# A change to a kernel

A Trainium2 kernel in Tile. Each change is traced through the code before it is run; then its result is given, and at the end why.

## The inputs

From the reference program:

~~~python
D_MODEL = 1024
BATCH = 1
SEQ = 2048
DEPTH = 1
MIX_WIDTH = 2 * D_MODEL
CHUNK = 128
GMLP_WIDTH = MIX_WIDTH // 2
GMLP_HEADS = 8
GMLP_HEAD_DIM = GMLP_WIDTH // GMLP_HEADS
SSD_WIDTH = MIX_WIDTH - GMLP_WIDTH
SSD_HEAD_DIM = 64
SSD_HEADS = SSD_WIDTH // SSD_HEAD_DIM
SSD_GROUPS = 4
HEADS_PER_GROUP = SSD_HEADS // SSD_GROUPS
D_STATE = 128
CONV_WIDTH = 4
CONV_DIM = SSD_WIDTH + 2 * SSD_GROUPS * D_STATE
IN_COLS = 3 * GMLP_WIDTH + SSD_WIDTH + CONV_DIM + SSD_HEADS
SPLITS = (GMLP_WIDTH, 2 * GMLP_WIDTH, 3 * GMLP_WIDTH,
          3 * GMLP_WIDTH + SSD_WIDTH, 3 * GMLP_WIDTH + SSD_WIDTH + CONV_DIM)
EPS = 1e-6
DT_MIN = 1e-3
DT_MAX = 1e-1
kernel_name = "hymba_gmlp_ssd_hybrid"
_first_inputs = setup_inputs
_narrow_inputs = setup_inputs
~~~

The reference program's inputs, by name, type and shape:

~~~text
x: float32 [1, 2048, 1024]
pre_norm_w: float32 [1, 1024]
w_in: float32 [1, 1024, 6160]
gmlp_v_norm_w: float32 [1, 1024]
gmlp_v_norm_b: float32 [1, 1024]
gmlp_ws: float32 [1, 8, 128, 128]
gmlp_bs: float32 [1, 8, 128]
gmlp_norm_w: float32 [1, 1024]
conv_w: float32 [1, 4, 2048]
conv_b: float32 [1, 2048]
dt_bias: float32 [1, 16]
a_log: float32 [1, 16]
d_skip: float32 [1, 16]
ssd_norm_w: float32 [1, 1024]
w_out: float32 [1, 2048, 1024]
post_norm_w: float32 [1, 1024]
~~~

## The kernel

This version passes the check below.

~~~python
from contextlib import ExitStack, nullcontext
import concourse.bass as bass
import concourse.tile as tile
from concourse import mybir
from concourse.masks import make_identity, make_upper_triangular
from concourse._compat import with_exitstack
F32 = mybir.dt.float32
F32R = mybir.dt.float32r
AF = mybir.ActivationFunctionType
ALU = mybir.AluOpType
PSUM = bass.MemoryType.PSUM
DRAM = bass.MemoryType.DRAM
P = 128
T = 512
NB = 4
NT = T // P
DM = 1024
KT = DM // P
NH = 16
NG = 4
HG = NH // NG
HD = 64
GC = HG * HD
WC = 512
EPS = 1e-6
RUN = 1.36
SPACE = 2.5
BEHIND = 5.4
LOOK_A = 2
LOOK_B = 3
PAIRS = ((0, 2), (1, 3))
PRODS = ("P1", "P2", "P6", "P7", "P5", "P3", "P4")
PLAIN_A = {"P1": (0, 0), "P2": (0, 1), "P4": (1, 1)}
PLAIN_B = {"P1": (0, 0), "P2": (1, 0), "P3": (1, 1)}
SETS = (("P1", "P2"), ("P6", "P7"), ("P4",), ("P5", "P3"))
ONES = tuple((m,) for m in ("P1", "P7", "P2", "P6", "P4", "P5", "P3"))
@with_exitstack
def hybrid_kernel(ctx: ExitStack, tc: tile.TileContext, x, x_t, pre_w, w_u, w_o, w_dt,
                  v_w, v_b, ws_t, bs_t, gn_w, conv_w, conv_b, dt_bias, a_log, d_skip, sn_w,
                  post_w, out):
    nc = tc.nc
    const = ctx.enter_context(tc.tile_pool(name="const", bufs=1))
    apool = ctx.enter_context(tc.tile_pool(name="apool", bufs=3))
    bpool = ctx.enter_context(tc.tile_pool(name="bpool", bufs=5))
    rpool = ctx.enter_context(tc.tile_pool(name="rpool", bufs=7))
    gpool = ctx.enter_context(tc.tile_pool(name="gpool", bufs=32))
    qpool = ctx.enter_context(tc.tile_pool(name="qpool", bufs=22))
    sm = ctx.enter_context(tc.tile_pool(name="sm", bufs=2))
    pj = ctx.enter_context(tc.tile_pool(name="pj", bufs=5, space=PSUM))
    ps = ctx.enter_context(tc.tile_pool(name="ps", bufs=3, space=PSUM))
    dram = ctx.enter_context(tc.tile_pool(name="dram", bufs=1, space=DRAM))
    def bank(name):
        return ps.tile([P, T], F32, name=name, tag="ps")
    def gfull(name):
        return gpool.tile([P, 3 + T], F32, name=name, tag="g")
    def gt(name):
        return gfull(name)[:, 0:T]
    def qt(name):
        return qpool.tile([P, GC], F32, name=name, tag="q")
    def rt(name):
        return rpool.tile([P, 2, T], F32, name=name, tag="r")
    hd = [[dram.tile([P, 2, T], F32, name=f"hd{b}_{j}") for j in range(4)] for b in range(NB)]
    a_d = [{(m, j): dram.tile([P, 2, 2, T], F32, name=f"as{p}{m}{j}") for m in PRODS for j in range(2)
            } for p in range(2)]
    s_d = {(p, m, j): dram.tile([P, 2, T], F32, name=f"s{p}{m}{j}") for p in range(2) for m in ("S2", "S3")
           for j in range(4)}
    t3_d = [dram.tile([P, 2, T], F32, name=f"t3{j}") for j in range(4)]
    t_d = {(u, j): dram.tile([P, 2, T], F32, name=f"t{u}{j}") for u in range(7) for j in range(2 if u < 6 else 4)}
    zs_d = [dram.tile([NT, P, DM], F32, name=f"zs{b}") for b in range(NB)]
    v_d = [dram.tile([NT, P, DM], F32, name=f"vd{b}") for b in range(NB)]
    raw_d = [[dram.tile([P, NB * T], F32, name=f"raw{g}_{i}") for i in range(4)] for g in range(NG)]
    y_d = [[dram.tile([P, 2, T], F32, name=f"yd{b}_{j}") for j in range(8)] for b in range(NB)]
    o_d = [[dram.tile([NT, P, WC], F32, name=f"od{b}_{n}") for n in range(2)] for b in range(NB)]
    ident = const.tile([P, P], F32, name="ident")
    make_identity(nc, ident)
    tri = const.tile([P, P], F32, name="tri")
    make_upper_triangular(nc, tri[:, :])
    ones = const.tile([P, P], F32, name="ones")
    nc.vector.memset(ones, 1.0)
    mhalf = const.tile([P, 8], F32, name="mhalf")
    nc.vector.memset(mhalf, -0.5)
    state = [const.tile([P, GC], F32, name=f"state{g % 2}") for g in range(2)]
    pre_c = const.tile([P, KT], F32, name="pre_c")
    y_c = const.tile([P, 16], F32, name="y_c")
    cw = const.tile([P, 16, 4], F32, name="cw")
    cb = const.tile([P, 16], F32, name="cb")
    hvec = const.tile([P, 3, NH], F32, name="hvec")
    na = const.tile([P, NH], F32, name="na")
    wdt = const.tile([P, KT, NH], F32, name="wdt")
    wsT = const.tile([P, 8, P], F32, name="wsT")
    SB = const.tile([P, 8, P], F32, name="SB")
    def setup():
        nc.sync.dma_start(out=cw, in_=conv_w)
        nc.sync.dma_start(out=cb, in_=conv_b)
        yield 60
        nc.sync.dma_start(out=y_c[:, 0:8], in_=gn_w)
        nc.sync.dma_start(out=y_c[:, 8:16], in_=sn_w)
        nc.sync.dma_start(out=wsT, in_=ws_t)
        nc.sync.dma_start(out=SB, in_=v_b.partition_broadcast(P).rearrange("p (h d) -> p h d", h=8))
        bsT = sm.tile([P, 8], F32, name="bsT", bufs=1)
        nc.sync.dma_start(out=bsT, in_=bs_t)
        yield 20
        nc.gpsimd.tensor_tensor(wsT, wsT, tri[:, :].unsqueeze(1).broadcast_to([P, 8, P]), ALU.mult)
        yield 30
        rs_ps = bank("rs_ps")
        for h in range(8):
            nc.tensor.matmul(rs_ps[:, h * 2:h * 2 + 2], lhsT=wsT[:, h, :], rhs=ones[:, 0:2], start=True, stop=True)
        rsum = sm.tile([P, 16], F32, name="rsum", bufs=1)
        nc.vector.tensor_copy(rsum, rs_ps[:, 0:16])
        for h in range(8):
            nc.vector.tensor_scalar(SB[:, h, :], SB[:, h, :], rsum[:, 2 * h:2 * h + 1], bsT[:, h:h + 1],
                                    ALU.mult, ALU.add)
    row_w = {}
    def row_weights(src):
        t = const.tile([P, DM], F32, name="row_w")
        nc.sync.dma_start(out=t, in_=src.partition_broadcast(P))
        return t
    def load(pieces):
        res = []
        for src in pieces:
            t = rt("r")
            nc.sync.dma_start(out=t, in_=src)
            res.append(t)
        return res
    def split(pool, name, t):
        w = pool.tile([P, 2, 2, T], F32R, name=name)
        nc.scalar.activation(w[:, :, 0, :], t, AF.Copy)
        nc.vector.tensor_tensor(w[:, :, 1, :], t, w[:, :, 0, :], ALU.subtract)
        return w
    def mm3(dst, a_hi, a_lo, b_hi, b_lo, first, last):
        nc.tensor.matmul(dst, lhsT=a_hi, rhs=b_hi, start=first, stop=False, skip_group_check=True)
        nc.tensor.matmul(dst, lhsT=a_hi, rhs=b_lo, start=False, stop=False, skip_group_check=True)
        return nc.tensor.matmul(dst, lhsT=a_lo, rhs=b_hi, start=False, stop=last, skip_group_check=True)
    def rsqrt_mean(ss, n, inv, name):
        ms = sm.tile([P, n], F32, name=name + "_ms")
        nc.vector.tensor_scalar(ms, ss, inv, EPS, ALU.mult, ALU.add)
        r = sm.tile([P, n], F32, name=name + "_r")
        nc.gpsimd.tensor_tensor(r, ms, mhalf[:, 0:n], ALU.pow)
        return r
    def rsqrt_mean2(ss, n, inv, name):
        tot = sm.tile([P, n], F32, name=name + "_tot")
        nc.vector.tensor_tensor(tot, ss[:, :, 0], ss[:, :, 1], ALU.add)
        return rsqrt_mean(tot, n, inv, name)
    junk = const.tile([P, WC], mybir.dt.bfloat16, name="junk")
    def sumsq(dst, src, n):
        nc.scalar.activation(junk[:, 0:n], src, AF.Square, accum_out=dst)
    tasks = []
    now = [0.0]
    last = [-9.0]
    step_end = []
    def advance(task):
        with tc.issue_after(step_end[0]) if step_end else nullcontext():
            d = next(task[1], None)
        if d is None:
            tasks.remove(task)
        else:
            task[0] = now[0] + d
    def spawn(gen, delay=0):
        task = [now[0] + delay, gen]
        tasks.append(task)
        if delay == 0:
            advance(task)
        return task
    def run_out(task):
        while task in tasks:
            advance(task)
    def run_tasks():
        due = [t for t in tasks if t[0] <= now[0]]
        if due and now[0] >= last[0] + (SPACE if len(due) == 1 else RUN):
            last[0] = now[0]
            for t in sorted(due, key=lambda t: t[0])[0:1 + len(due) // 4]:
                advance(t)
    stores = []
    def store(dst, src, then=None):
        stores.append((now[0] + BEHIND, dst, src, then))
    def flush(until):
        while stores and stores[0][0] <= until:
            _, dst, src, then = stores.pop(0)
            nc.sync.dma_start(out=dst, in_=src)
            if then:
                then()
    kept = {}
    def prep(b):
        xs = []
        for j in range(4):
            if b:
                halves = [gt("x") for _ in range(2)]
            else:
                t = rt("x")
                halves = [t[:, kk, :] for kk in range(2)]
            for kk in range(2):
                nc.sync.dma_start(out=halves[kk], in_=x_t[b, j, :, kk, :])
            xs += halves
        if b == 0:
            for i, v in enumerate((dt_bias, a_log, d_skip)):
                nc.sync.dma_start(out=hvec[:, i, :], in_=v.partition_broadcast(P))
        else:
            yield 4
        ssp = bank("ss_ps")
        for k in range(KT):
            sq = gt("sq")
            nc.scalar.activation(sq, xs[k], AF.Square)
            for c in range(NT):
                nc.tensor.matmul(ssp[:, 2 * c:2 * c + 2], lhsT=sq[:, c * P:(c + 1) * P], rhs=ones[:, 0:2],
                                 start=k == 0 and c == 0, stop=k == KT - 1 and c == NT - 1, skip_group_check=True)
            if b and k % 4 == 3:
                yield 0
        r = rsqrt_mean(ssp[:, 0:2 * NT].rearrange("p (c i) -> p c i", i=2)[:, :, 0], NT, 1.0 / DM, "x")
        dg = gt("dg").rearrange("p (c n) -> p c n", c=NT)
        nc.vector.tensor_tensor(dg, ident[:, :].unsqueeze(1).broadcast_to([P, NT, P]),
                                r[:, :].unsqueeze(2).broadcast_to([P, NT, P]), ALU.mult)
        if b:
            yield 0
        else:
            nc.scalar.activation(na, hvec[:, 1, :], AF.Exp)
            nc.vector.tensor_scalar(na, na, -1.0, None, ALU.mult)
        rp = bank("r_ps")
        nc.tensor.matmul(rp, lhsT=ones, rhs=dg.rearrange("p c n -> p (c n)"), start=True, stop=True)
        rb = gt("rb")
        nc.vector.tensor_copy(rb, rp)
        dtp = bank("dt_ps")
        for j in range(4):
            for kk in range(2):
                k = 2 * j + kk
                nc.vector.scalar_tensor_tensor(xs[k], xs[k], pre_c[:, k:k + 1], rb, ALU.mult, ALU.mult)
                nc.sync.dma_start(out=hd[b][j][:, kk, :], in_=xs[k])
            if b < 2:
                kept[b, j] = xs[2 * j:2 * j + 2]
            for kk in range(2):
                k = 2 * j + kk
                for c in range(NT):
                    nc.tensor.matmul(dtp[:, c * NH:(c + 1) * NH], lhsT=xs[k][:, c * P:(c + 1) * P], rhs=wdt[:, k, :],
                                     start=k == 0 and c == 0, stop=k == KT - 1 and c == NT - 1, skip_group_check=True)
            if b:
                yield 0
        d = sm.tile([P, NG, NT, HG], F32, name=f"dt{b}", bufs=1)
        bias = hvec[:, 0, :].rearrange("p (g h) -> p g h", g=NG)
        for c in range(NT):
            nc.vector.tensor_tensor(d[:, :, c, :], dtp[:, c * NH:(c + 1) * NH].rearrange("p (g h) -> p g h", g=NG),
                                    bias, ALU.add)
        spawn(dt_chain(b, d), 20)
    dts = {}
    def dt_chain(b, d):
        shp = [P, NG, NT, HG]
        v1 = sm.tile(shp, F32, name="dt_v1", bufs=1)
        v2 = sm.tile(shp, F32, name="dt_v2", bufs=1)
        v3 = sm.tile(shp, F32, name="dt_v3", bufs=1)
        nc.scalar.activation(v1, d, AF.Abs)
        nc.scalar.activation(v1, v1, AF.Exp, scale=-1.0)
        nc.vector.tensor_scalar(v2, v1, 2.0, None, ALU.add)
        nc.vector.reciprocal(v2, v2)
        nc.vector.tensor_tensor(v1, v1, v2, ALU.mult)
        nc.vector.tensor_tensor(v2, v1, v1, ALU.mult)
        nc.vector.tensor_scalar(v3, v2, 1.0 / 17, None, ALU.mult)
        for n in (15, 13, 11, 9, 7, 5, 3):
            nc.vector.scalar_tensor_tensor(v3, v3, 1.0 / n, v2, ALU.add, ALU.mult)
        nc.vector.scalar_tensor_tensor(v3, v3, 1.0, v1, ALU.add, ALU.mult)
        nc.vector.tensor_scalar(v3, v3, 2.0, None, ALU.mult)
        nc.vector.scalar_tensor_tensor(d, d, 0.0, v3, ALU.max, ALU.add)
        da = v1
        na_v = na[:, :].rearrange("p (g h) -> p g h", g=NG)
        for c in range(NT):
            nc.vector.tensor_tensor(da[:, :, c, :], d[:, :, c, :], na_v, ALU.mult)
        yield 9
        n64 = NG * NT * HG
        cps = bank("cs_ps")
        da_f = da[:, :, :, :].rearrange("p g c h -> p (g c h)")
        nc.tensor.matmul(cps[:, 0:n64], lhsT=tri, rhs=da_f, start=True, stop=True)
        nc.tensor.matmul(cps[:, n64:2 * n64], lhsT=ones, rhs=da_f, start=True, stop=True)
        cs = sm.tile([P, n64], F32, name=f"cs{b}", bufs=1)
        nc.vector.tensor_copy(cs, cps[:, 0:n64])
        rest = sm.tile([P, n64], F32, name="rest", bufs=1)
        nc.vector.tensor_tensor(rest, cps[:, n64:2 * n64], cs, ALU.subtract)
        ex = sm.tile([P, 2, n64], F32, name=f"ex{b}", bufs=1)
        nc.scalar.activation(ex[:, :, :].rearrange("p a n -> p (a n)"), cps[:, 0:2 * n64], AF.Exp)
        nc.scalar.activation(rest, rest, AF.Exp)
        dte = sm.tile(shp, F32, name=f"dte{b}", bufs=1)
        nc.vector.tensor_tensor(dte, d, rest[:, :].rearrange("p (g c h) -> p g c h", g=NG, c=NT), ALU.mult)
        yield 0
        tps = bank("cst_ps")
        nc.tensor.transpose(out=tps[0:n64, 0:P], in_=cs, identity=ident)
        rows = qt("rows")[0:n64, 0:P]
        nc.vector.tensor_copy(rows, tps[0:n64, 0:P])
        scr = dram.tile([n64, P], F32, name=f"scr{b}")
        nc.sync.dma_start(out=scr, in_=rows)
        dts[b] = dict(dt=d, dte=dte, cs=cs, ex=ex, scr=scr)
    def hv(t, g, c):
        return t[:, g, c, :].unsqueeze(2).broadcast_to([P, HG, HD])
    def ev(t, i, g, c):
        o = (g * NT + c) * HG
        return t[:, i, o:o + HG].unsqueeze(2).broadcast_to([P, HG, HD])
    def h4(ap):
        return ap.rearrange("p (h d) -> p h d", h=HG)
    raw_in = set()
    zs_in = set()
    class Ssd:
        def __init__(self, b, g):
            self.b, self.g, self.d = b, g, dts.get(b)
            self.raw, self.cv, self.E, self.zs, self.ops, self.xtok, self.y = {}, {}, {}, {}, {}, {}, {}
        def load_raw(self, i):
            b, g = self.b, self.g
            raw = self.raw[i] = gfull("cv_raw")
            if b:
                nc.sync.dma_start(out=raw, in_=raw_d[g][i][:, b * T - 3:(b + 1) * T])
            else:
                nc.vector.memset(raw[:, 0:3], 0.0)
                nc.sync.dma_start(out=raw[:, 3:3 + T], in_=raw_d[g][i][:, 0:T])
        def conv(self, i):
            g = self.g
            ti = (2 * g, 2 * g + 1, 8 + g, 12 + g)[i]
            raw = self.raw.pop(i)
            cv = self.cv[i] = gt("cv_out")
            nc.scalar.activation(cv, raw[:, 0:T], AF.Identity, scale=cw[:, ti, 0:1], bias=cb[:, ti:ti + 1])
            for j in range(1, 4):
                nc.vector.scalar_tensor_tensor(cv, raw[:, j:j + T], cw[:, ti, j:j + 1], cv, ALU.mult, ALU.add)
        def silus(self):
            for i in range(4):
                nc.scalar.activation(self.cv[i], self.cv[i], AF.Silu)
        def load_e(self, c):
            o = (self.g * NT + c) * HG
            E = self.E[c] = gt("E").rearrange("p (h l) -> p h l", h=HG)
            nc.sync.dma_start(out=E, in_=dts[self.b]["scr"][o:o + HG, :].rearrange("h l -> (h l)").partition_broadcast(P)
                              .rearrange("p (h l) -> p h l", h=HG))
        def decay(self, c):
            o = (self.g * NT + c) * HG
            E = self.E[c]
            for h in range(HG):
                nc.scalar.activation(E[:, h, :], E[:, h, :], AF.Relu, scale=-1.0,
                                     bias=dts[self.b]["cs"][:, o + h:o + h + 1])
        def exps(self):
            for c in range(NT):
                nc.scalar.activation(self.E[c], self.E[c], AF.Exp, scale=-1.0)
        def load_z(self, c):
            z = self.zs[c] = qt("zs")
            nc.sync.dma_start(out=z, in_=zs_d[self.b][c, :, self.g * GC:(self.g + 1) * GC])
        def tok_x(self, half):
            tp = bank("xt_tp")
            for i in range(2):
                for cc in range(2):
                    c = 2 * half + cc
                    nc.tensor.transpose(out=tp[:, cc * GC + i * P:cc * GC + (i + 1) * P],
                                        in_=self.cv[i][:, c * P:(c + 1) * P], identity=ident)
            xt = gt("xtok")
            nc.scalar.activation(xt, tp, AF.Copy)
            for cc in range(2):
                self.xtok[2 * half + cc] = xt[:, cc * GC:(cc + 1) * GC]
        def tok_b(self):
            bT, cT = self.cv[2], self.cv[3]
            self.btok = gt("btok")
            tp = bank("bt_tp")
            for c in range(NT):
                nc.tensor.transpose(out=tp[:, c * P:(c + 1) * P], in_=bT[:, c * P:(c + 1) * P], identity=ident)
            nc.scalar.activation(self.btok, tp, AF.Copy)
            cbp = bank("cb_ps")
            for c in range(NT):
                cs = slice(c * P, (c + 1) * P)
                nc.tensor.matmul(cbp[:, cs], lhsT=bT[:, cs], rhs=cT[:, cs], start=True, stop=True)
            self.cbm = gt("cbm").rearrange("p (c n) -> p c n", c=NT)
            nc.vector.tensor_tensor(self.cbm, cbp[:, :].rearrange("p (c n) -> p c n", c=NT),
                                    tri[:, :].unsqueeze(1).broadcast_to([P, NT, P]), ALU.mult)
            self.ss = sm.tile([P, NT], F32, name="s_ss")
        def operands(self, c):
            g, d = self.g, dts[self.b]
            E = self.E[c]
            nc.vector.tensor_tensor(E, E, self.cbm[:, c, :].unsqueeze(1).broadcast_to([P, HG, P]), ALU.mult)
            xc = h4(self.xtok[c])
            xdt = qt("xdt")
            nc.vector.tensor_tensor(h4(xdt[:, :]), xc, hv(d["dt"], g, c), ALU.mult)
            xde = qt("xde")
            nc.gpsimd.tensor_tensor(h4(xde[:, :]), xc, hv(d["dte"], g, c), ALU.mult)
            dsk = hvec[:, 2, g * HG:(g + 1) * HG].unsqueeze(2).broadcast_to([P, HG, HD])
            nc.gpsimd.tensor_tensor(xc, xc, dsk, ALU.mult)
            self.ops[c] = xdt, xde
        def chunk(self, c):
            b, g, d, cT, st = self.b, self.g, dts[self.b], self.cv[3], state[self.g % 2]
            xdt, xde = self.ops.pop(c)
            E = self.E.pop(c)
            first = b == 0 and c == 0
            yps = bank("y_ps")
            for h in range(HG):
                nc.tensor.matmul(yps[:, h * HD:(h + 1) * HD], lhsT=E[:, h, :], rhs=xdt[:, h * HD:(h + 1) * HD],
                                 start=True, stop=True)
            if not first:
                nc.tensor.matmul(yps[:, GC:2 * GC], lhsT=cT[:, c * P:(c + 1) * P], rhs=st, start=True, stop=True)
            sps = bank("st_ps")
            nc.tensor.matmul(sps[:, 0:GC], lhsT=self.btok[:, c * P:(c + 1) * P], rhs=xde, start=True, stop=True)
            if first:
                nc.vector.tensor_copy(st, sps[:, 0:GC])
            else:
                nc.gpsimd.tensor_tensor(h4(st[:, :]), h4(st[:, :]), ev(d["ex"], 1, g, c), ALU.mult)
                nc.vector.tensor_tensor(st, st, sps[:, 0:GC], ALU.add)
            y = self.y[c] = qt("y")
            nc.vector.tensor_tensor(y, yps[:, 0:GC], self.xtok.pop(c), ALU.add)
            if not first:
                yo = qt("yo")
                nc.vector.tensor_tensor(h4(yo[:, :]), h4(yps[:, GC:2 * GC]), ev(d["ex"], 0, g, c), ALU.mult)
                nc.gpsimd.tensor_tensor(y, y, yo, ALU.add)
            nc.gpsimd.tensor_tensor(y, y, self.zs.pop(c), ALU.mult)
            sumsq(self.ss[:, c:c + 1], y, GC)
        def norm(self):
            r = rsqrt_mean(self.ss, NT, 1.0 / GC, "s")
            for c in range(NT):
                nc.scalar.activation(self.y[c], self.y[c], AF.Copy, scale=r[:, c:c + 1])
            self.out = y_tiles(self.b, self.y, 4 + self.g)
    def ssd_stream():
        order = [(b, 2 * u + n) for u in range(2) for n in range(2) for b in range(NB)]
        def ready(b, g):
            return all((bb, g) in raw_in for bb in range(b + 1))
        cur, prev = Ssd(*order[0]), None
        for i in range(4):
            cur.load_raw(i)
            if i % 2:
                yield 5
                cur.conv(i - 1)
                yield 0
                cur.conv(i)
                yield 0
        cur.silus()
        for n in range(len(order) + 1):
            nxt = Ssd(*order[n + 1]) if n + 1 < len(order) else None
            if nxt:
                while not ready(nxt.b, nxt.g):
                    yield 5
            if cur:
                while (cur.b, cur.g // 2) not in zs_in:
                    yield 5
                for c in range(NT):
                    cur.load_e(c)
                cur.tok_x(0)
                yield 0
                cur.tok_x(1)
            yield 0
            if cur:
                cur.tok_b()
                cur.decay(0)
                cur.decay(1)
                yield 0
            if not cur:
                yield 8
                for _ in prev.out:
                    yield 0
                return
            if nxt:
                nxt.load_raw(0)
            cur.load_z(0)
            cur.decay(2)
            cur.decay(3)
            yield 0
            cur.exps()
            cur.load_z(1)
            yield 0
            cur.operands(0)
            yield 0
            for c in range(NT):
                if nxt:
                    nxt.conv(c)
                    if c + 1 < NT:
                        nxt.load_raw(c + 1)
                if prev and c < 2:
                    next(prev.out, None)
                yield 0
                if c + 1 < NT:
                    cur.operands(c + 1)
                cur.chunk(c)
                if c + 2 < NT:
                    cur.load_z(c + 2)
                yield 0
            if nxt:
                nxt.silus()
            cur.norm()
            yield 0
            prev, cur = cur, nxt
    y_in = set()
    def y_tiles(b, yg, j):
        for i in range(2):
            if i:
                yield 0
            tp = bank("y_tp")
            for c in range(NT):
                nc.tensor.transpose(out=tp[:, c * P:(c + 1) * P], in_=yg[c][:, i * P:(i + 1) * P], identity=ident)
            yT = gt("yT")
            nc.scalar.activation(yT, tp, AF.Copy, scale=y_c[:, 2 * j + i:2 * j + i + 1])
            store(y_d[b][j][:, i, :], yT, lambda i=i: y_in.add((b, j, i)))
    v_mv = {}
    vst = [sm.tile([P, NT, 2, 6], F32, name=f"v_st{b}", bufs=1) for b in range(NB)]
    def v_stats(b):
        mv = sm.tile([P, NT, 2], F32, name=f"v_mv{b}", bufs=1)
        for c in range(NT):
            nc.vector.bn_aggr(mv[:, c, :], vst[b][:, c, :, :])
        ms = sm.tile([P, NT], F32, name="v_ms")
        nc.vector.tensor_scalar(ms, mv[:, :, 1], 1.0, EPS, ALU.mult, ALU.add)
        r = sm.tile([P, NT], F32, name=f"v_r{b}", bufs=1)
        nc.gpsimd.tensor_tensor(r, ms, mhalf[:, 0:NT], ALU.pow)
        v_mv[b] = mv, r
        yield 0
    gate = {}
    def spatial(b, hp):
        cols = slice(hp * GC, (hp + 1) * GC)
        mv, r = v_mv[b]
        v = []
        for c in range(NT):
            vc = qt("v")
            nc.sync.dma_start(out=vc, in_=v_d[b][c, :, cols])
            v.append(vc)
        yield 6
        for vc, c in zip(v, range(NT)):
            nc.vector.scalar_tensor_tensor(vc, vc, mv[:, c, 0:1], row_w["v"][:, cols], ALU.subtract, ALU.mult)
            nc.scalar.activation(vc, vc, AF.Copy, scale=r[:, c:c + 1])
        yield 8
        yg = []
        for half in range(2):
            sps = bank("s_ps")
            for cc in range(2):
                c = 2 * half + cc
                for i in range(2):
                    h = 2 * hp + i
                    nc.tensor.matmul(sps[:, cc * 256 + i * P:cc * 256 + (i + 1) * P], lhsT=wsT[:, h, :],
                                     rhs=v[c][:, i * P:(i + 1) * P], start=True, stop=True)
            for cc in range(2):
                y = qt("y")
                nc.vector.tensor_tensor(y, sps[:, cc * 256:(cc + 1) * 256],
                                        SB[:, 2 * hp:2 * hp + 2, :].rearrange("p h d -> p (h d)"), ALU.add)
                yg.append(y)
            if half == 0:
                yield 0
        gate[b, hp] = yg
    spatial_task = {}
    g_ss = {}
    def gate_in(b, hp, c, t):
        if c == 0:
            run_out(spatial_task[b, hp])
            g_ss[b, hp] = sm.tile([P, NT, 2], F32, name="g_ss")
        y, ss = gate[b, hp][c], g_ss[b, hp]
        nc.vector.tensor_tensor(y, y, t[:, 0:GC], ALU.mult)
        sg = qt("sg")
        nc.scalar.activation(sg, t[:, GC:2 * GC], AF.Silu)
        nc.gpsimd.tensor_tensor(y, y, sg, ALU.mult)
        for i in range(2):
            sumsq(ss[:, c, i:i + 1], y[:, i * P:(i + 1) * P], P)
        if c == NT - 1:
            spawn(gate_out(b, hp), 4)
    def gate_out(b, hp):
        yg, ss = gate[b, hp], g_ss[b, hp]
        r = rsqrt_mean(ss[:, :, :].rearrange("p c i -> p (c i)"), NT * 2, 1.0 / P, "g")
        for c in range(NT):
            for i in range(2):
                nc.scalar.activation(yg[c][:, i * P:(i + 1) * P], yg[c][:, i * P:(i + 1) * P], AF.Copy,
                                     scale=r[:, 2 * c + i:2 * c + i + 1])
        yield 14
        yield from y_tiles(b, yg, hp)
    def stage(t, in_psum, func=AF.Copy):
        if not in_psum and func == AF.Copy:
            return t
        s = gt("stage")
        nc.scalar.activation(s, t, func)
        return s
    def use_z(u):
        def f(b, n, c, t, in_psum):
            s = stage(t, in_psum, AF.Silu)
            store(zs_d[b][c, :, n * WC:(n + 1) * WC], s, lambda: c == NT - 1 and zs_in.add((b, n)))
        return f
    def use_xbc(u):
        def f(b, n, i, t, in_psum):
            g = 2 * u + n
            store(raw_d[g][i][:, b * T:(b + 1) * T], stage(t, in_psum), lambda: i == 3 and raw_in.add((b, g)))
        return f
    def use_v(u):
        done = {}
        def f(b, n, c, t, in_psum):
            s = stage(t, in_psum)
            nc.vector.bn_stats(vst[b][:, c, n, :], s)
            store(v_d[b][c, :, n * WC:(n + 1) * WC], s)
            done[b] = done.get(b, 0) + 1
            if done[b] == 2 * NT:
                spawn(v_stats(b))
        return f
    def use_uz(u):
        def f(b, n, c, t, in_psum):
            gate_in(b, 2 * u + n, c, t)
        return f
    oss = {}
    first_half = {}
    def use_o(u):
        def f(b, n, c, t, in_psum):
            if b not in oss:
                oss[b] = sm.tile([P, NT, 2], F32, name=f"o_ss{b}", bufs=1)
            ss = oss[b]
            sumsq(ss[:, c, n:n + 1], t, WC)
            nc.vector.tensor_tensor(t, t, row_w["post"][:, n * WC:(n + 1) * WC], ALU.mult)
            if (b, c) not in first_half:
                first_half[b, c] = n
                store(o_d[b][n][c], t)
                return
            r = rsqrt_mean2(ss[:, c:c + 1, :], 1, 1.0 / DM, "o")
            rows = slice((b * NT + c) * P, (b * NT + c + 1) * P)
            xr, other = waiting.pop((b, c))
            for m, o in ((1 - n, other), (n, t)):
                h = slice(m * WC, (m + 1) * WC)
                nc.vector.scalar_tensor_tensor(xr[m], o, r, xr[m], ALU.mult, ALU.add)
                store(out[rows, h], xr[m])
        return f
    waiting = {}
    def bring(b, c):
        rows = slice((b * NT + c) * P, (b * NT + c + 1) * P)
        n = first_half[b, c]
        other = gt("other")
        nc.sync.dma_start(out=other, in_=o_d[b][n][c])
        xr = [gt("xres") for _ in range(2)]
        for m in range(2):
            nc.sync.dma_start(out=xr[m], in_=x[rows, m * WC:(m + 1) * WC])
        waiting[b, c] = xr, other
    UNITS = [(use_xbc(0), True, SETS, 2), (use_z(0), False, SETS, 2), (use_xbc(1), True, SETS, 2),
             (use_v(0), False, SETS, 2), (use_uz(0), False, SETS, 2), (use_uz(1), False, SETS, 2),
             (use_o(0), False, ONES, 4)]
    def a_piece(u, p, m, k, j):
        b = PAIRS[p][m]
        if u < 6:
            return hd[b][2 * k + j]
        assert all((b, (0 if k else 4) + j, i) in y_in for i in range(2))
        return y_d[b][(0 if k else 4) + j]
    s2_in, s3_in = {}, {}
    def make_a(u, p, name, j):
        piece = lambda m, k: a_piece(u, p, m, k, j)
        tt = nc.vector.tensor_tensor
        if u == 0 and name in ("P1", "P2"):
            yield
            b, i = PAIRS[p][0], 2 * PLAIN_A[name][1] + j
            while (b, i) not in kept:
                advance(preps[b])
            w = apool.tile([P, 2, 2, T], F32R, name="a")
            for kk, h in enumerate(kept.pop((b, i))):
                nc.scalar.activation(w[:, kk, 0, :], h, AF.Copy)
                nc.vector.tensor_tensor(w[:, kk, 1, :], h, w[:, kk, 0, :], ALU.subtract)
            yield w
            return
        if name in PLAIN_A and not 1 < u < 6:
            t, = load([piece(*PLAIN_A[name])])
            yield
            w = split(apool, "a", t)
            if u == 1:
                store(a_d[p][name, j], w[:, :, :, :].bitcast(F32))
            yield w
            return
        if 0 < u < 6:
            yield
            w = apool.tile([P, 2, 2, T], F32R, name="a")
            nc.sync.dma_start(out=w[:, :, :, :].bitcast(F32), in_=a_d[p][name, j][:, :, :, :])
            yield w
            return
        if u == 0:
            yield
        if name == "P6":
            if u == 0:
                t, q, r = load([piece(0, 0), piece(1, 0), piece(1, 1)])
                tt(t, t, q, ALU.subtract)
                s3_in[p, j] = t
                tt(r, r, t, ALU.subtract)
                s2 = s2_in[p, j] = [gt("s2") for _ in range(2)]
                for kk in range(2):
                    nc.gpsimd.tensor_copy(s2[kk], r[:, kk, :])
                t = r
            else:
                q, t = load([piece(1, 1), s_d[p, "S3", j]])
                yield
                tt(t, q, t, ALU.subtract)
                store(s_d[p, "S2", j], t)
        elif name == "P7":
            if u == 0:
                t = s3_in.pop((p, j))
            else:
                t, q = load([piece(0, 0), piece(1, 0)])
                yield
                tt(t, t, q, ALU.subtract)
                store(s_d[p, "S3", j], t)
        elif name == "P5":
            t, q = load([piece(1, 0), piece(1, 1)])
            if u:
                yield
            tt(t, t, q, ALU.add)
        elif u == 0:
            t, = load([piece(0, 1)])
            s2 = s2_in.pop((p, j))
            for kk in range(2):
                tt(t[:, kk, :], t[:, kk, :], s2[kk], ALU.subtract)
        else:
            t, q = load([piece(0, 1), s_d[p, "S2", j]])
            yield
            tt(t, t, q, ALU.subtract)
        w = split(apool, "a", t)
        if u == 0:
            store(a_d[p][name, j], w[:, :, :, :].bitcast(F32))
        yield w
    t3 = {}
    def make_b(u, name, j):
        piece = lambda k, n: w_u[u, k, n, j] if u < 6 else w_o[k, n, j]
        tt = nc.vector.tensor_tensor
        if name in PLAIN_B:
            t, = load([piece(*PLAIN_B[name])])
            yield
        elif name == "P6":
            if u < 6:
                q, t, r = load([piece(0, 1), piece(1, 1), piece(0, 0)])
                yield
                tt(t, t, q, ALU.subtract)
                t3[u, j] = t
            else:
                t, r = load([t3_d[j], piece(0, 0)])
                yield
            tt(r, t, r, ALU.add)
            store(t_d[u, j], r)
            t = r
        elif name == "P7":
            if u < 6:
                yield
                t = t3.pop((u, j))
            else:
                t, q = load([piece(1, 1), piece(0, 1)])
                yield
                tt(t, t, q, ALU.subtract)
                store(t3_d[j], t)
        elif name == "P5":
            t, q = load([piece(0, 1), piece(0, 0)])
            yield
            tt(t, t, q, ALU.subtract)
        else:
            t, q = load([piece(1, 0), t_d[u, j]])
            yield
            tt(t, t, q, ALU.subtract)
        yield split(bpool, "b", t)
    steps = []
    for u, (_, _, sets, nj) in enumerate(UNITS):
        for st in sets:
            for p in range(2):
                for name in st:
                    for j in range(nj):
                        steps.append((u, p, name, j, name == st[0] and j == 0, name == st[-1] and j == nj - 1))
    made_a, made_b = {}, {}
    looked = [0, 0, 0, 0]
    def look_ahead(i):
        def upto(w, n, do):
            while looked[w] < len(steps) and looked[w] <= n:
                do(looked[w], *steps[looked[w]][:4])
                looked[w] += 1
        def load_a(n, u, p, name, j):
            made_a[n] = make_a(u, p, name, j)
            next(made_a[n])
        def load_b(n, u, p, name, j):
            if p == 0:
                made_b[u, name, j] = make_b(u, name, j)
                next(made_b[u, name, j])
        def do_a(n, u, p, name, j):
            made_a[n] = next(made_a[n])
        def do_b(n, u, p, name, j):
            if p == 0:
                made_b[u, name, j] = next(made_b[u, name, j])
        if i == 0:
            upto(0, 0, load_a)
            upto(1, 0, load_b)
        upto(2, i + LOOK_A, lambda *a: (load_a(*a) if looked[0] <= a[0] else None, do_a(*a),
                                        looked.__setitem__(0, max(looked[0], a[0] + 1))))
        upto(3, i + LOOK_B, lambda *a: (load_b(*a) if looked[1] <= a[0] else None, do_b(*a),
                                        looked.__setitem__(1, max(looked[1], a[0] + 1))))
        upto(0, i + LOOK_A + 1, load_a)
        upto(1, i + LOOK_B + 1, load_b)
    live = {}
    def after(u, p, name, c, acc):
        use, _, sets, _ = UNITS[u]
        m1, m2 = PAIRS[p]
        alone = len(sets) == len(PRODS)
        t = live.setdefault((u, p, c), {})
        tt = nc.vector.tensor_tensor
        if name == "P1":
            t["1"] = gt("p1")
            nc.scalar.activation(t["1"], acc, AF.Copy)
        elif name == "P2":
            if alone:
                o = gt("c11")
                tt(o, t["1"], acc, ALU.add)
                use(m1, 0, c, o, False)
            else:
                use(m1, 0, c, acc, True)
        elif name == "P6":
            if alone:
                t["2"] = t["1"]
                tt(t["3"], t["3"], acc, ALU.add)
            else:
                t["2"] = gt("u2")
            tt(t["2"], t["1"], acc, ALU.add)
        elif name == "P7":
            t["3"] = gt("u3") if alone else t["1"]
            tt(t["3"], t["1"], acc, ALU.add)
        elif name == "P5":
            o = t["3"]
            tt(o, t["3"], acc, ALU.add)
            if alone:
                tt(t["2"], t["2"], acc, ALU.add)
            use(m2, 1, c, o, False)
        elif name == "P3":
            tt(t["2"], t["2"], acc, ALU.add)
            use(m1, 1, c, t["2"], False)
        else:
            o = gt("c21")
            tt(o, t["3"], acc, ALU.add)
            use(m2, 0, c, o, False)
    WANTED = ((0, 0, 3), (1, 0, 7), (2, 0, 17), (3, 0, 19), (2, 1, 21), (0, 1, 23), (3, 1, 25), (1, 1, 27))
    nc.sync.dma_start(out=pre_c, in_=pre_w)
    nc.sync.dma_start(out=wdt, in_=w_dt)
    preps = {0: spawn(prep(0))}
    preps[1] = spawn(prep(1))
    spawn(setup(), 3)
    preps[2] = spawn(prep(2), 12)
    preps[3] = spawn(prep(3), 26)
    accs = {}
    for i, (u, p, name, j, first, fin) in enumerate(steps):
        _, channels, _, nj = UNITS[u]
        at = i - 28 * u
        if at == 0:
            if u == 1:
                spawn(ssd_stream(), 4)
            if u == 3:
                row_w["v"] = row_weights(v_w)
            if u == 6:
                row_w["post"] = row_weights(post_w)
        for uu in (4, 5):
            for b, n, w in WANTED:
                if i == uu * 28 + w - 5:
                    spatial_task[b, 2 * (uu - 4) + n] = spawn(spatial(b, 2 * (uu - 4) + n), 1)
        look_ahead(i)
        A, B = made_a.pop(i), made_b[u, name, j]
        for c in range(NT):
            if u == 6 and name in ("P3", "P5") and j == nj - 2:
                bring(PAIRS[p][name == "P5"], c)
            if first:
                accs[c] = pj.tile([P, T], F32, name="acc", tag="pj")
            cs = slice(c * P, (c + 1) * P)
            for kk in range(2):
                a, b_ = A[:, kk], B[:, kk]
                st, en = first and kk == 0, fin and kk == 1
                if channels:
                    m = mm3(accs[c], b_[:, 0, cs], b_[:, 1, cs], a[:, 0, :], a[:, 1, :], st, en)
                else:
                    m = mm3(accs[c], a[:, 0, cs], a[:, 1, cs], b_[:, 0, :], b_[:, 1, :], st, en)
            step_end[:] = [m.ins]
            now[0] += RUN
            if j == nj - 1:
                after(u, p, name, c, accs[c])
            with tc.issue_after(step_end[0]):
                flush(now[0])
            run_tasks()
    assert not tasks
    flush(now[0] + 99)
def layout(inputs):
    import numpy as np
    g = {k: np.asarray(v) for k, v in inputs.items()}
    w, wo = g["w_in"][0], g["w_out"][0]
    u, v, zg, z, xbc, dt = np.split(w, [1024, 2048, 3072, 4096, 6144], axis=1)
    xs, bm, cm = np.split(xbc, [1024, 1536], axis=1)
    uz = [np.concatenate([a, c], axis=1) for a, c in zip(np.split(u, 4, 1), np.split(zg, 4, 1))]
    xb = [np.concatenate(t, axis=1) for t in zip(np.split(xs, 4, 1), np.split(bm, 4, 1), np.split(cm, 4, 1))]
    pair = lambda a, c: np.concatenate([a, c], axis=1)
    units = [pair(xb[0], xb[1]), z, pair(xb[2], xb[3]), v, pair(uz[0], uz[1]), pair(uz[2], uz[3])]
    cut = lambda a: a.reshape(2, -1, 2, P, 2, WC).transpose(0, 4, 1, 3, 2, 5)
    cols = lambda a: a.reshape(-1, P).T
    xt = g["x"][0].reshape(NB, T, 4, 2, P).transpose(0, 2, 4, 3, 1)
    res = dict(
        x=g["x"][0], x_t=xt, pre_w=cols(g["pre_norm_w"][0]), w_u=np.stack([cut(a) for a in units]),
        w_o=cut(np.concatenate([wo[1024:], wo[:1024]])),
        w_dt=dt.reshape(KT, P, NH).transpose(1, 0, 2),
        v_w=g["gmlp_v_norm_w"][0], v_b=g["gmlp_v_norm_b"][0], ws_t=g["gmlp_ws"][0].transpose(2, 0, 1),
        bs_t=g["gmlp_bs"][0].T, gn_w=cols(g["gmlp_norm_w"][0]),
        conv_w=g["conv_w"][0].T.reshape(16, P, 4).transpose(1, 0, 2), conv_b=cols(g["conv_b"][0]),
        dt_bias=g["dt_bias"][0], a_log=g["a_log"][0], d_skip=g["d_skip"][0], sn_w=cols(g["ssd_norm_w"][0]),
        post_w=g["post_norm_w"][0])
    return {k: np.ascontiguousarray(a) for k, a in res.items()}
def kernel(**inputs):
    import concourse.bacc as bacc
    from concourse.bass_utils import run_bass_kernel_spmd
    arrays = layout(inputs)
    nc = bacc.Bacc("TRN2", target_bir_lowering=False, num_devices=1)
    args = {k: nc.dram_tensor(k, a.shape, mybir.dt.from_np(a.dtype), kind="ExternalInput").ap()
            for k, a in arrays.items()}
    args["out"] = nc.dram_tensor("out", arrays["x"].shape, F32, kind="ExternalOutput").ap()
    with tile.TileContext(nc, schedule_with_timeline_sim=True) as tc:
        hybrid_kernel(tc, **args)
    r = run_bass_kernel_spmd(nc, [arrays], core_ids=[0])
    return r.results[0]["out"].reshape(inputs["x"].shape)
~~~

## The check

Each version is built for the chip and then run in the instruction-level simulator with its race detector on. The run must end, and the outputs must be finite and agree with the reference within bounds. A version can fail by a data race, a semaphore race, a deadlock, NaN or inf, wrong values, a read of memory that it has not written, or a refusal by the build. The simulator fills memory that was never written with NaN and refuses most reads of bytes that still belong to an earlier tile. Tile gives a tile its slot at its first write; tiles of one tag take their slots in the order in which the code first writes them, while other ready work may be reordered; a deadlock over slots is found when the kernel is built. The race detector takes semaphore waits and drains, with what follows from them, as order. Queue order serves between TensorE's matmuls and transposes, except in the row-tile case below; on another engine it does not order a compute instruction's write after an earlier compute instruction's read, whatever the distance. It also counts as data races, when nothing orders them, two engines on one PSUM bank and 32-partition quadrant, reads included; two matmuls from different row tiles of one tiling mode into one bank and quadrant; and two Pool instructions in which different Q7 cores both read or both write the same 16 partitions, the cores being counted from each operand's start partition. A wait on an engine's compute instruction covers its earlier compute instructions. Most reads of SBUF or PSUM bytes last written under another tensor's name are refused, padding included.

## Change 1, to the kernel above

~~~diff
--- before.py
+++ after.py
@@ -196,15 +196,18 @@
                 nc.sync.dma_start(out=hvec[:, i, :], in_=v.partition_broadcast(P))
         else:
             yield 4
-        ssp = bank("ss_ps")
-        for k in range(KT):
+        total = gt("sq")
+        nc.scalar.activation(total, xs[0], AF.Square)
+        for k in range(1, KT):
             sq = gt("sq")
             nc.scalar.activation(sq, xs[k], AF.Square)
-            for c in range(NT):
-                nc.tensor.matmul(ssp[:, 2 * c:2 * c + 2], lhsT=sq[:, c * P:(c + 1) * P], rhs=ones[:, 0:2],
-                                 start=k == 0 and c == 0, stop=k == KT - 1 and c == NT - 1, skip_group_check=True)
-            if b and k % 4 == 3:
-                yield 0
+            (nc.gpsimd if b else nc.vector).tensor_tensor(total, total, sq, ALU.add)
+        if b:
+            yield 9
+        ssp = bank("ss_ps")
+        for c in range(NT):
+            nc.tensor.matmul(ssp[:, 2 * c:2 * c + 2], lhsT=total[:, c * P:(c + 1) * P], rhs=ones[:, 0:2],
+                             start=True, stop=True)
         r = rsqrt_mean(ssp[:, 0:2 * NT].rearrange("p (c i) -> p c i", i=2)[:, :, 0], NT, 1.0 / DM, "x")
         dg = gt("dg").rearrange("p (c n) -> p c n", c=NT)
         nc.vector.tensor_tensor(dg, ident[:, :].unsqueeze(1).broadcast_to([P, NT, P]),
@@ -810,8 +813,12 @@
     spawn(setup(), 3)
     preps[2] = spawn(prep(2), 12)
     preps[3] = spawn(prep(3), 26)
+    LAST = 3
+    groups = [[i] for i in range(len(steps) - LAST)] + [list(range(len(steps) - LAST, len(steps)))]
     accs = {}
-    for i, (u, p, name, j, first, fin) in enumerate(steps):
+    for group in groups:
+        i = group[0]
+        u, p, name, j = steps[i][:4]
         _, channels, _, nj = UNITS[u]
         at = i - 28 * u
         if at == 0:
@@ -825,28 +832,31 @@
             for b, n, w in WANTED:
                 if i == uu * 28 + w - 5:
                     spatial_task[b, 2 * (uu - 4) + n] = spawn(spatial(b, 2 * (uu - 4) + n), 1)
-        look_ahead(i)
-        A, B = made_a.pop(i), made_b[u, name, j]
+        if u == 6 and name in ("P3", "P5") and any(steps[n][3] == nj - 2 for n in group):
+            for c in range(NT):
+                bring(PAIRS[p][name == "P5"], c)
+        for n in group:
+            look_ahead(n)
+        made = [(made_a.pop(n), made_b[u, name, steps[n][3]], steps[n]) for n in group]
         for c in range(NT):
-            if u == 6 and name in ("P3", "P5") and j == nj - 2:
-                bring(PAIRS[p][name == "P5"], c)
-            if first:
-                accs[c] = pj.tile([P, T], F32, name="acc", tag="pj")
             cs = slice(c * P, (c + 1) * P)
-            for kk in range(2):
-                a, b_ = A[:, kk], B[:, kk]
-                st, en = first and kk == 0, fin and kk == 1
-                if channels:
-                    m = mm3(accs[c], b_[:, 0, cs], b_[:, 1, cs], a[:, 0, :], a[:, 1, :], st, en)
-                else:
-                    m = mm3(accs[c], a[:, 0, cs], a[:, 1, cs], b_[:, 0, :], b_[:, 1, :], st, en)
-            step_end[:] = [m.ins]
-            now[0] += RUN
-            if j == nj - 1:
-                after(u, p, name, c, accs[c])
-            with tc.issue_after(step_end[0]):
-                flush(now[0])
-            run_tasks()
+            for A, B, (_, _, _, j, first, fin) in made:
+                if first:
+                    accs[c] = pj.tile([P, T], F32, name="acc", tag="pj")
+                for kk in range(2):
+                    a, b_ = A[:, kk], B[:, kk]
+                    st, en = first and kk == 0, fin and kk == 1
+                    if channels:
+                        m = mm3(accs[c], b_[:, 0, cs], b_[:, 1, cs], a[:, 0, :], a[:, 1, :], st, en)
+                    else:
+                        m = mm3(accs[c], a[:, 0, cs], a[:, 1, cs], b_[:, 0, :], b_[:, 1, :], st, en)
+                step_end[:] = [m.ins]
+                now[0] += RUN
+                if j == nj - 1:
+                    after(u, p, name, c, accs[c])
+                with tc.issue_after(step_end[0]):
+                    flush(now[0])
+                run_tasks()
     assert not tasks
     flush(now[0] + 99)
 def layout(inputs):
~~~

### Trace

1. Hunks in order.
   - `prep`, first part: the 32 small matmuls over eight squares become a running sum `total` (tag "g", [128,512] F32). It is built on VectorE for b=0 and on Pool for b>0. Four matmuls then write bank `ss_ps` (tag "ps"), each `start=True, stop=True`.
   - `prep`, yields: the two `yield 0` at k=3 and k=7 go, and one `yield 9` comes in.
   - Main loop, head: steps are put in groups. All are single except the last three.
   - Main loop, `bring`: it moves before `look_ahead` and runs for all four c at once (12 tiles of tag "g").
   - Main loop, body: c becomes the outer loop and the steps of a group the inner one. `accs[c]` (tag "pj") is unchanged.

2. Values of the sum. `total` is the square of xs[0], and k=1..7 are added, which makes eight terms. Each matmul contracts 128 partitions against `ones[:, 0:2]` into columns 2c:2c+2. Four groups share the bank with disjoint columns. Each one's first_mm clears bits and not data, and none accumulates later, so all eight columns survive. The value equals the old sum up to rounding.

3. Operands of the add. `nc.gpsimd.tensor_tensor(total, total, sq, ALU.add)` has three SBUF operands from partition 0. Each Q7 core reads and writes its own 16 partitions, and Tile places the waits against ScalarE's `sq`. It is legal. `total` is first written whole by the activation, before any add.

4. Slots of "g" in `prep` for b>0: 8 x halves, `total`, and one `sq` in turn. A `sq` is freed after its add. That is about 10 of 32 for each prep, with two preps open at most near here, so no cycle shows.

5. Last group. For u=6 the sets are ONES with nj=4, so the last four steps are P3, p=1, j=0..3, and the group is j=1,2,3. `first` holds only at j=0, which is a single group, so `accs[0..3]` exist (4 of 5 slots). For each c the order j=1,2,3 ends with `stop` at j=3, and `after` runs only then.
   `apool` has 3 buffers. The group holds three a tiles, while `look_ahead` clamps at `len(steps)` and makes no more. `bpool` has 5 and the group needs 3. It closes.

6. `bring` moved earlier. P3 with p=1 brings b=1, whose `first_half` was set at P2, dozens of steps before. The o_d store was flushed 5.4 units after that. P5 with p=0 brings b=2, stored at P4 with p=0, and P4 with p=1 lies between. For p=1 two whole steps (10.88 units) pass after P4's last c, more than `BEHIND`. Peak of "g": 16 live sums plus 12 brought, which is 28 of 32. It holds.

7. Do the changed yields of `prep` move the writes of `hd` past their readers? In u=0, p=0, P6 (step 8, j=0) loads `piece(0, 0), piece(1, 0), piece(1, 1)`, that is hd[0][0], hd[2][0] and hd[2][2]. `if u == 0: yield` puts this load in the second `next`, done by `upto(2, i + LOOK_A, ...)` at step 6. There k=24 run_tasks calls have been made and now=32.64. Only `kept` (b<2, P1/P2) forces a prep forward; nothing does so for hd[2].

8. The old schedule, as a test of the method, with now=1.36k.
   - prep1 is advanced at k=5 and 7, forced twice at step 2, then at k=9, 12, 13 and 15.
   - prep2 (due 12): k=10 loads, k=14 half of the squares, k=16 the other half, k=19 dg, k=20 j=0, k=23 j=1, k=24 j=2 (due 31.28, ahead of dt0 at 32.12 and prep3 at 32.56).
   - hd[2][2] is thus emitted just before step 6 and the load is good. k=27 gives j=3 before step 7.

9. The new schedule.
   - k=3: setup. k=5 (6.80): prep1 squares, due 15.8.
   - Step 2 (10.88): `while (b, i) not in kept` advances prep1 twice, through dg and j=0.
   - k=9: prep1 j=1. k=10 (13.60): prep2 loads, due 17.6. k=12: prep1 j=2. k=13: prep1 j=3.
   - k=14 (19.04): prep2 squares, `yield 9`, due 28.04. k=15: prep1 ends. k=17: dt0, due 32.12.
   - k=20 (27.20): prep3 loads, due 31.2.
   - k=21 (28.56): prep2 alone is due, but `SPACE` asks for 29.70.
   - k=22 (29.92): prep2 dg. k=23 (31.28): prep2 j=0, which emits hd[2][0].
   - k=24 (32.64): three are due, and the earliest is prep3 (31.2), so prep3 does its squares.

10. Step 6 now begins with only hd[2][0] emitted. The load of hd[2][2] is traced before any `nc.sync.dma_start(out=hd[b][j][:, kk, :], ...)` for b=2, j=2. Had prep2 won at k=24 it would have reached only j=1, so the tie order does not matter. Tile derives read-after-write from traced order. The read comes first in the code, so the later write cannot feed it. The DRAM tile has no writer at that point, and its bytes are NaN or have no slot.

11. Is there a guard? `a_piece` asserts only on `y_in` for u=6. For u<6 it returns `hd[b][2 * k + j]` at once. Nothing closes it. Step 7 (k=28) likewise wants hd[2][1] and hd[2][3], of which j=3 needs three more advances of prep2 in four calls shared with dt0.

12. Weighing. The sum on Pool, the grouping and the moved `bring` hold. The longer delay in `prep` is certain, since the task clock is a fixed count at trace time, and it leaves hd[2][2] read before it is written. The forecast is a read of never-written memory. The NaN it would carry into S3 and S2 comes second, and a build refusal of a read from an unwritten tile is a smaller possibility.

Verdict before the run: it reads memory that it has not written, or goes out of bounds (chance of passing: 4 in 100).

### Result

The version produced NaN or inf.

~~~text
NonfiniteError: hd2_2_94 has 131072 nan elements, 100%
~~~

## Trying a fix

Steps 9 and 10 found this: `hd2_2` is `hd[2][2]`, and 131072 is all of its 128 × 2 × 512 elements, loaded before prep2 wrote them. `a_piece` must advance the unfinished `prep` first; that also covers step 11's later pieces and keeps `yield 9`.

~~~diff
--- before.py
+++ after.py
@@ -181,4 +181,5 @@
                 then()
     kept = {}
+    hd_in = set()
     def prep(b):
         xs = []
@@ -228,4 +229,5 @@
                 nc.vector.scalar_tensor_tensor(xs[k], xs[k], pre_c[:, k:k + 1], rb, ALU.mult, ALU.mult)
                 nc.sync.dma_start(out=hd[b][j][:, kk, :], in_=xs[k])
+            hd_in.add((b, j))
             if b < 2:
                 kept[b, j] = xs[2 * j:2 * j + 2]
@@ -619,4 +621,6 @@
         b = PAIRS[p][m]
         if u < 6:
+            while (b, 2 * k + j) not in hd_in:
+                advance(preps[b])
             return hd[b][2 * k + j]
         assert all((b, (0 if k else 4) + j, i) in y_in for i in range(2))
~~~

Every read of `hd` now follows both of its writes in traced order, so Tile can order them. Forced advances take no "r" tile. They could crowd "g" or "ps": near steps 10 and 11 the sums, `s2` tiles and prep3 come to about 28 of 32, and two open `dt_ps` banks leave one of three. Both counts fit, and prep3 is forced through before the later sums grow. A miscounted slot cycle remains the main risk. Chance of passing: 88 in 100.

The patched version passed the check.

The pass confirms that writing `hd` ahead of its readers cures the fault, though the patched version was not run on a chip. All hunks of the change stay, `yield 9` included. A recount of the patched schedule finds that the new guard forces only `prep(2)`, twice, at step 6, which traces j=1 and j=2; `prep(2)` was already due there, so none of its waiting time is given up. The try was wrong that prep3 is forced through: `prep(3)` reaches j=2 in the 38th `run_tasks` call and j=3 in the 40th, before step 10 asks for `hd[3]`. Nor are two `dt_ps` banks open at once, since `prep(2)` ends in the 29th call and `prep(3)` opens its own in the 35th. The forecast's 28 of 32 is an estimate that the pass does not measure.

## Why change 1 failed

The deciding rule comes from the code: tasks advance on a count fixed at trace time, and Tile takes dependencies from traced order, so a store traced after a load cannot feed it.

In the passing kernel the unguarded `return hd[b][2 * k + j]` was protected by timing alone: `prep(2)` reached j=2 in the 24th `run_tasks` call, just before that load. A chip would be harmed too: it would read whatever HBM held.

The trace in hindsight. The forecast was right: steps 7 and 9 to 11 reached the real cause, and recounting both schedules gives the same times.

Step 6 is false in "For p=1 two whole steps (10.88 units) pass after P4's last c". `ONES` runs both pairs per product, so the four P5 steps of p=0 also lie between: six steps, 32.64 units. The conclusion there stands.

Step 10 left open "NaN or have no slot", and step 12 put the NaN second to the read itself. The result settles both: the tile exists and the NaN is reported at it, with no build refusal. Step 12 is also false in carrying the NaN into S3: S3 for j=0 is `hd[0][0]` minus `hd[2][0]`, both written before step 6, and only S2 takes in `hd[2][2]`. The 28-slot peak in step 6 rests on an estimate. The patched version's pass shows that the slots suffice, but not that count.

To carry over. When a change alters the yields or delays of a generator whose stores other code reads by a fixed trace-time schedule, recount the calls up to each first read and look for a guard that forces the writer first.
